# A change to a kernel

A Trainium2 kernel in raw Bass. Each change is traced through the code before it is run; then its result is given, and at the end why.

## The inputs

From the reference program:

~~~python
D_MODEL = 1024
BATCH = 1
SEQ = 512
DEPTH = 2
CHUNK = 64
MIX_WIDTH = D_MODEL
ATT_HEADS = 8
ATT_HEAD_DIM = 64
ATT_WIDTH = ATT_HEADS * ATT_HEAD_DIM
LEFT_CHUNKS = 8
BAND = (LEFT_CHUNKS + 1) * CHUNK
REL_CLIP = 256
RET_HEADS = 4
RET_HEAD_DIM = 128
RET_WIDTH = RET_HEADS * RET_HEAD_DIM
SPLIT_WIDTHS = (ATT_WIDTH, ATT_WIDTH, ATT_WIDTH, ATT_WIDTH,
                RET_WIDTH, RET_WIDTH, RET_WIDTH, RET_WIDTH)
IN_WIDTH = sum(SPLIT_WIDTHS)
EPS = 1e-6
ROPE_BASE = 10000.0
NEG_INF = -1e30
DEPTH_2 = 1
D_MIX = D_MODEL
N_MIXERS = 4
GROUP_W = D_MIX // N_MIXERS
HEAD_DIM = 64
N_HEADS_GROUP = GROUP_W // HEAD_DIM
QK_SCALE = HEAD_DIM ** -0.5
POOL_WINDOWS = (2, 4, 8, 16)
POOL_CH = GROUP_W // len(POOL_WINDOWS)
MAX_WINDOW = 16
RWKV_DECAY_LORA = 64
RWKV_A_LORA = 64
RWKV_GATE_LORA = 128
RWKV_COLS = 3 * GROUP_W + RWKV_DECAY_LORA + RWKV_A_LORA + RWKV_GATE_LORA
RWKV_GN_EPS = 64e-5
GLA_GATE_LORA = 16
GLA_GATE_TAU = 16.0
GLA_COLS = 4 * GROUP_W + GLA_GATE_LORA
def setup_inputs(seed=0):
    out = dict(first_inputs(seed))
    for name, value in second_inputs(seed + 1).items():
        if name != "x":
            out[name + "_2"] = value
    return out
def setup_inputs(seed=0):
    import zlib
    import numpy as np
    out = dict(_drawn_inputs(seed))
    spreads = {}
    factors = {'rel_bias': 6.771,
     'pool_b_2': 8.0,
     'rwkv_w2_2': 2.879,
     'rwkv_k_k_2': 15.825,
     'rwkv_ln_w_2': 2.683,
     'rwkv_ln_b_2': 29.314}
    for name, (base, spread) in spreads.items():
        noise = np.random.default_rng([zlib.crc32(name.encode()), seed]).standard_normal(out[name].shape)
        drawn = base * np.exp(spread * noise) if base else spread * noise
        out[name] = __import__('jax').numpy.asarray(drawn.astype(out[name].dtype))
    for name, factor in factors.items():
        out[name] = (out[name] * factor).astype(out[name].dtype)
    return out
~~~

## The kernel

This version passes the check below. Parts that the changes do not touch are left out, as marked.

~~~python
import itertools
import math
from contextlib import ExitStack
import concourse.bass as bass
import numpy as np
from concourse import mybir
F32 = mybir.dt.float32
F32R = mybir.dt.float32r
I32 = mybir.dt.int32
ALU = mybir.AluOpType
ACT = mybir.ActivationFunctionType
AX_X = mybir.AxisListType.X
# ... lines 13 to 26 left out
G = 256
# ... lines 28 to 38 left out
FFN_NORM, MIX_NORM, LAST_NORM = (2, 4), 3, 6
MID_NORM = FFN_NORM[0]
GAINS = ("gain0", "gain1", "final norm_ffn1", "norm_mix", "norm_ffn2", "final_gain", "norm_final")
NEXT_NORM = {0: 1, 1: MID_NORM, 2: MIX_NORM, 3: 4, 4: LAST_NORM}
BEFORE_NORM = {b: a for a, b in NEXT_NORM.items()}
TIME_BEFORE = {1: 0, 2: 1, MIX_NORM: 2, 4: MIX_NORM, LAST_NORM: 4}
ATT_STEPS = [(j, q) for j in range(ATT_HEADS // 2) for q in range(TT)]
OUT_PIECES = ((0, 2), (2, 4), (4, 6), (6, 7), (7, 8))
# ... lines 47 to 63 left out
for _sem, _names in (
        ("rwkv operands by T", "sigma in,a gate in,gate out,key norm,key turned,bonus in,tokA turned,tokB turned"),
        ("rwkv operands by S", "rwkv tanh,rwkv sigmoid,sigma,a gate,g tok,key squares,key spread,rwkv exps,rwkv fades,bonus,tokA,tokB,"
                               "rwkv own,X preset,XT preset"),
        ("rwkv operands by V", "key floored,key scaled,sigma summed,sigma before,rE,rwkv landed,rwkv mixed"),
        ("inverse by T", "AT product,X product,A_ak product,Gv product,M_rk product,M_rb product,W1 product,"
                         "W2T product,X step,XT step,Pm product"),
        ("inverse by V", "X made,AT,X,XT made,A_ak,M_rk,M_rb,W2T"),
        ("inverse by S", "Pm,Gv,W1")):
    SHARED_BY.update((_name, _sem) for _name in _names.split(","))
class Signals:
    def __init__(self, nc, ctx, known):
        self.nc, self.ctx, self.known = nc, ctx, known
        self.sems, self.count, self.at, self.bank = {}, {}, {}, {}
    def sem(self, name):
        if self.known is None:
            name = "counting"
        if name not in self.sems:
            self.sems[name] = self.ctx.enter_context(self.nc.semaphore(name.replace(" ", "_")))
        return self.sems[name]
    def loads(self, name):
        self.count.setdefault(name, 0)
        return self.sem(name)
    def of(self, name, *key):
        if self.known is None:
            return self.sem(name), 1
        name, value = self.known[(name, *key)]
        return self.sem(name), value
class Engine:
    def __init__(self, e, signals):
        self.e, self.signals, self.last, self.seen = e, signals, None, {}
    def up(self, name, *key, by=1):
        s, sem = self.signals, SHARED_BY.get(name, name)
        s.count[sem] = s.count.get(sem, 0) + by
        s.at[(name, *key)] = self.last = (sem, s.count[sem])
        return s.sem(sem), by
    def mark(self, name, *key):
        if self.last:
            self.signals.at[(name, *key)] = self.last
    def before(self):
        return self.signals.sem(self.last[0]), self.last[1]
    def wait_ge(self, sem, value):
# ... lines 106 to 111 stand in the diff
        product = lambda g: [t["w_tok"][n, g, u] for u in range(4)]
        order += [t["w_rot"][n, f] for f in range(8)] + product(0) + product(1) + product(2)
        order += [t["w_qk"][n, f] for f in QK_ORDER] + [t["w_ag"][n, f] for f in range(4)]
        order += [t["w_out"][n, g, half, pair] for g, half, pair in OUT_STEPS]
    def feed_forward(which):
        units = [t["w_ffn_in"][which, f] for f in range(2 * FT)]
        return units + [t["w_ffn_out"][which, f][:, a:min(a + UNIT, D_FF)]
                        for f in range(KT) for a in range(0, D_FF, UNIT)]
    def mixer_tiles(*tiles):
        return [t["w_mix_f"][f] for f in tiles]
    def mixer_group(g):
        return [t["w_mix_tok"][g, u] for u in range(4)]
    order += feed_forward(0)
    order += mixer_tiles(0, 1)
    order += mixer_tiles(10, 12, 11, 13) + mixer_group(0)
    order += [t["w_mix_ga"]] + mixer_tiles(14, 16, 15, 17)
    values, projections = mixer_group(1), mixer_tiles(*range(2, 10))
    order += values[0:3] + [projections[0], values[3]] + projections[1:]
    order += [t["w_mix_out"][f] for f in range(KT)] + [t["w_mix_out_rwkv"][u] for u in range(2)]
    return order + feed_forward(1)
class Region:
    def __init__(self, nc, names, at, end):
        self.nc, self.names, self.at, self.end = nc, names, -(-at // 32) * 32, end
    def room(self, name, *shape, dt=F32):
        self.names[name] = self.names.get(name, 0) + 1
        size = -(-int(np.prod(shape)) * 4 // 32) * 32
        assert self.at + size <= self.end, (name, self.at + size, self.end)
        h = self.nc.alloc_sbuf_tensor_at(f"sb_{name}_{self.names[name]}", [P, *shape], dt, offset=self.at)
        self.at += size
        return h[(slice(None),) * (1 + len(shape))]
class Memory:
    def __init__(self, nc, ctx):
        names = {}
        region = lambda at, end: Region(nc, names, at, end)
        stay = region(nc.sbuf_base, nc.sbuf_usable_end // 32 * 32)
        end = stay.end
        self.x = stay.room("x", KT, SEQ)
        self.raw = stay.room("raw", RAW, UNIT)
# ... lines 150 to 157 left out
        self.inv_rms = stay.room("inv_rms", SEQ)
        self.inv_rms_t = stay.room("inv_rms_t", TT)
# ... lines 160 to 163 left out
        self.cos, self.sin = stay.room("cos", SEQ), stay.room("sin", SEQ)
        self.weighed_sum, self.inv_mid = self.cos, self.sin
# ... lines 166 to 173 left out
    def layer(self, region, phase_at, end, first):
# ... lines 175 to 186 left out
        m.rot = r.room("rot", 4, SEQ)
# ... lines 188 to 207 left out
    def mixers(self, region, rotary_at, xg_at, phase_at, end):
# ... lines 209 to 211 left out
        m.rows = r.room("rows", 2, G)
        m.lora = r.room("lora", 2, G)
        m.gla_w2 = r.room("gla_w2", G)
# ... lines 215 to 217 left out
        m.y_tok = {name: r.room(f"y_{name}", TT, G) for name in ("hgrn", "rwkv", "gla")}
# ... lines 219 to 247 left out
        kept_at = end - 4 * TT * G
        m.g_tok = region(kept_at, end).room("g_tok", TT, G)
# ... lines 250 to 259 left out
        m.W1 = region(at_AT, kept_at).room("W1", TT, G)
        r = region(y_at, kept_at)
        m.y_high = r.room("y_high", KT, SEQ, dt=F32R)
        m.offset = r.room("offset", TT, G)
# ... lines 264 to 266 left out
        m.U = flat(m.kkE).rearrange("p (a b) -> p a b", b=G)
# ... lines 268 to 301 left out
def over_tiles(ap, n=TT):
    return ap.unsqueeze(1).to_broadcast([P, n, ap.shape[-1]])
# ... lines 304 to 309 left out
    both = bass.AP(left.tensor, left.offset, [list(left.ap[0]), [2 * size, n], [right.offset + size - left.offset, 2],
                                              [1, size]])
# ... lines 312 to 320 left out
def landed(name, t):
    by_vector = name not in ("rg", "v") and (name != "av" or t % 2)
    return name + (" landed by V" if by_vector else " landed by S")
def squares_by(norm):
    return "squares added" if norm == 0 else "squares pooled"
def tensor_engine(e, s, mem, units):
    p, of, bank = Engine(e, s), s.of, s.bank
    banks, x = mem.banks, mem.x
    emptied, held, turn, used = [None] * BANKS, set(), [0], [0]
    def take(key, freed_by):
        i = turn[0] % BANKS
        while i in held:
            turn[0] += 1
            i = turn[0] % BANKS
        turn[0] += 1
        if emptied[i]:
            p.wait_ge(*of(*emptied[i]))
        bank[key], emptied[i] = i, freed_by
        return i
# ... lines 340 to 396 left out
                    a = (mem.xg_high[:, k, blk(t)], mem.xg_low[:, k, blk(t)])
                    last = three_passes(banks[i][:, :], a, (high[:, c], low[:, c]), k == 0, k == KT - 1)
                    step += 1
                    if step == 8:
                        last.then_inc(*p.up("weights used", n))
                    elif step % (8 // pieces) == 0:
                        yield
            if u < KT // 2 - 1:
                yield
        p.mark(name, key)
        for i in out:
            held.discard(i)
        yield
    def rms_norm(n):
        rms_sums(n)
        rms_spread(n)
    def rms_sums(n):
        p.wait_ge(*of(squares_by(n), n, KT - 1))
        i = take(("rms", n), ("rms root", n))
        for t in range(TT):
            e.matmul(banks[i][:, t:t + 1], mem.square_sum[:, blk(t)], mem.ones[:, 0:1], start=True,
                     stop=True).then_inc(*p.up("rms", n))
    def spread(i, column, *signal):
        for t in range(TT):
            made = e.matmul(banks[i][:, blk(t)], column[:, t:t + 1].to_broadcast([P, P]), mem.ident, start=True, stop=True)
        made.then_inc(*p.up(*signal))
    def rms_spread(n):
        i = take(("rms spread", n), ("rms ready", n))
        p.wait_ge(*of("rms side", n))
        spread(i, mem.inv_rms_t, "rms spread", n)
    def last_norm():
        n = LAST_NORM
        i = take(("rms", n), None)
        sums = ((("squares pooled", n, KT - 2), mem.square_sum), (("square", n, KT - 1), mem.square[:, (KT - 1) % 2, :]))
        for k, (made, squares) in enumerate(sums):
            p.wait_ge(*of(*made))
            for t in range(TT):
                last = e.matmul(banks[i][:, t:t + 1], squares[:, blk(t)], mem.ones[:, 0:1], start=k == 0 and t == 0,
                                stop=k == 1, skip_group_check=True)
        last.then_inc(*p.up("rms", n))
        i = take(("rms spread", n), None)
        p.wait_ge(*of("rms side", n))
        spread(i, mem.inv_rms_t, "rms spread", n)
    def mid_sums():
        n = MID_NORM
        p.wait_ge(*of("squares pooled", n, KT - 1))
        p.wait_ge(*of("squares weighed", KT - 1))
        i = take(("rms", n), ("mid scaled",))
        for k, sums in enumerate((mem.square_sum, mem.weighed_sum)):
            for t in range(TT):
                at = 4 * k + t
                e.matmul(banks[i][:, at:at + 1], sums[:, blk(t)], mem.ones[:, 0:1], start=True,
                         stop=True).then_inc(*p.up("rms", n))
    def mid_spread():
        i = take(("mid spread",), ("mid ready",))
        p.wait_ge(*of("mid scaled"))
        spread(i, mem.mid_roots[:, 0, :], "mid spread")
        i = take(("rms spread", MID_NORM), ("rms ready", MID_NORM))
        p.wait_ge(*of("rms side", MID_NORM))
        spread(i, mem.inv_rms_t, "rms spread", MID_NORM)
    def output_product(n, n_units, k_tiles, rhs, made):
        for f in range(KT):
            feature_major(("out", n, f), ("out added", n, f), n_units, k_tiles, rhs, made)
    def xg_low(n):
        return lambda k: ("xg low", n, k)
    def layer(n):
        m = mem.layers[n]
        p.mark("TensorE at", "layer", n)
        def projected(name, f, *freed_by):
            feature_major((name, n, f), freed_by, 1, KT, xg, xg_low(n))
        for f in range(8):
            name = "rq" if f < 4 else "rk"
            projected(name, f % 4, "rotated", n, name, f % 4 // 2)
            if f == 2:
                rms_sums(n)
            elif f == 3:
                rms_spread(n)
        for _ in token_major("rv", n, 1, n):
            pass
        def ret_scores(pair, j):
            width = (TT - j) * P
            out = [banks[take(("ret scores", n, 2 * pair + k, j), ("decayed", n, 2 * pair + k, j))][:, 0:width]
                   for k in range(2)]
# ... lines 480 to 488 left out
        def ret_values(h):
            i = take(("ret values", n, h), ("ret normed", n, h))
# ... lines 491 to 542 left out
        def turn_inverses(j):
            i = take(("inverses", n, j), ("inverse rows", n, j))
            p.wait_ge(*of("inverses spread", n, j))
# ... lines 546 to 608 left out
    def keep_busy(n):
        i = take(("unread", turn[0]), None)
        for _ in range(n):
            e.matmul(banks[i][:, :], mem.ones, mem.inv_rms, start=True, stop=True)
    def mixers():
# ... lines 614 to 619 left out
        rms_norm(n)
# ... lines 621 to 626 left out
        def linear_attention(name, fill):
# ... lines 628 to 638 left out
            def scores(n):
                size, x2 = ORDER[n], m.E2[n % 2]
                p.wait_ge(*of("factors", name, n))
                if size <= 64:
                    two = [take(("pairs", name, n, k), ("pairs taken", name, n, k)) for k in range(2)]
                    for g in range(2):
                        for t in range(TT):
                            for k, i in enumerate(two):
                                et, at = x2[64 * k:64 * k + 64, g, blk(t)], g * G + t * 64
# ... lines 648 to 676 left out
            for half in range(2):
# ... lines 678 to 681 left out
                for t in (2 * half, 2 * half + 1):
                    for h in HEADS:
# ... lines 684 to 691 left out
                        at = (t % 2) * G + h * 64
# ... lines 693 to 722 left out
        def operand_steps():
# ... lines 724 to 736 left out
            for half in range(2):
                i = take(("gate out", half), ("g tok", half))
                p.wait_ge(*of("rwkv sigmoid"))
                for j in range(2):
                    group(banks[i][:, j * G:(j + 1) * G], [(m.mixed[:, 7, blk(2 * half + j)], m.lora[:, 1, :])],
                          "gate out", half)
            for f in range(2):
                i = take(("key turned", f), ("key scaled", f))
                p.wait_ge(*of("key spread"))
# ... lines 746 to 769 left out
    def inverse(m):
# ... lines 771 to 815 left out
        def side_products():
            for two in HEAD_PAIRS:
                gram("A_ak", two, m.kI, m.kkE)
                yield
                for h in two:
                    v_cols = slice(G + h * 64, G + (h + 1) * 64)
# ... lines 822 to 874 left out
    def recurrence(m):
# ... lines 876 to 899 left out
        for c in range(n_chunks):
# ... lines 901 to 918 left out
            if c < n_chunks - 1:
                i = take(("S step", c), ("S", c + 1))
                p.wait_ge(*of("U", c))
                for f in range(2):
                    lo, hi = blk(f), slice(G + f * P, G + (f + 1) * P)
                    group(banks[i][:, lo], [(m.tokA[r, t, hi], m.tokB[r, t, hi]),
                                            (m.tokB[r, t, lo], m.U[r, t, lo])], "S step", c)
            if c % 2 == 1:
                p.wait_ge(*of("U", c))
                p.wait_ge(*of("M_rb", 3))
                for h in HEADS:
                    v_cols, o_cols = slice(G + h * 64, G + (h + 1) * 64), slice(h * 64, (h + 1) * 64)
# ... lines 931 to 971 left out
def vector_engine(e, s, mem, units):
    v, of, x = Engine(e, s), s.of, mem.x
    done, used = [0], [0]
    def bank(*key):
        return mem.banks[s.bank[key]]
    def tt(out, a, b, op, *signal):
        v.wait_ge(*v.before())
        e.tensor_tensor(out, a, b, op).then_inc(*v.up(*signal))
# ... lines 980 to 998 left out
    STEP = ("VectorE step",)
    def fence(*key):
        v.mark("VectorE at", *key)
        for name in ("TensorE at", "ScalarE at", "GpSimdE at"):
            if s.known and (name, *key) in s.known:
                v.wait_ge(*of(name, *key))
    def split_through(end):
        while done[0] < min(end, len(units)):
            n = done[0]
            done[0] += 1
            width, slot = units[n].shape[-1], n % SPLIT
            v.wait_ge(*of("weights high", n))
            tt(mem.w_low[:, slot, 0:width], mem.raw[:, n % RAW, 0:width],
               mem.w_high[:, slot, 0:width].bitcast(F32), ALU.subtract, "weights split", n)
    def use(n=1):
        for _ in range(n):
            split_through(used[0] + SPLIT)
            used[0] += 1
    def xg_low(norm, f):
        v.wait_ge(*of("xg high", norm, f))
        stt(mem.xg_low[:, f, :], x[:, f, :], mem.col(GAINS[norm], f), mem.xg_high[:, f, :].bitcast(F32),
            ALU.mult, ALU.subtract, "xg low", norm, f)
    def sum_squares(norm):
        split_through(used[0] + SPLIT)
        for f in range(1, KT):
            v.wait_ge(*of("square", norm, f))
            tt(mem.square_sum, mem.square_sum, mem.square[:, f % 2, :], ALU.add, "squares added", norm, f)
    def rms_norm(n):
        v.mark("VectorE at norm", n)
        v.wait_ge(*of("rms root", n))
        recip(mem.inv_rms_t, mem.inv_rms_t, "rms side", n)
    def weigh(f):
        v.wait_ge(*of("square", LAST_NORM, f))
        ts(x[:, f, :], x[:, f, :], mem.col(GAINS[LAST_NORM], f), None, ALU.mult, ALU.bypass, *STEP)
    def last_norm():
        n = LAST_NORM
        weigh(KT - 1)
        v.wait_ge(*of("rms root", n))
# ... lines 1037 to 1043 stand in the diff
    def weigh_square(f):
        v.wait_ge(*of("square", MID_NORM, f))
        if f:
            stt(mem.weighed_sum, mem.square[:, f % 2, :], mem.mid_weight[:, f:f + 1], mem.weighed_sum, ALU.mult,
                ALU.add, "squares weighed", f)
        else:
            ts(mem.weighed_sum, mem.square_sum, mem.mid_weight[:, 0:1], None, ALU.mult, ALU.bypass,
               "squares weighed", 0)
    def mid_norm():
        n, (inv_mid, squares, inv_ffn) = MID_NORM, (mem.mid_roots[:, k, :] for k in range(3))
        v.mark("VectorE at norm", n)
        v.wait_ge(*of("mid root"))
        recip(inv_mid, inv_mid, *STEP)
        tt(squares, inv_mid, inv_mid, ALU.mult, *STEP)
        tt(squares, bank("rms", n)[:, TT:2 * TT], squares, ALU.mult, "mid scaled")
        v.wait_ge(*of("rms root", n))
        recip(inv_ffn, inv_ffn, *STEP)
        tt(mem.inv_rms_t, inv_mid, inv_ffn, ALU.mult, "rms side", n)
    def layers_normed(f):
        v.wait_ge(*of("mid ready"))
        stt(x[:, f, :], x[:, f, :], mem.col("final_gain", f), mem.inv_mid, ALU.mult, ALU.mult, *STEP)
    def rounded_low(low, value, high, *key):
        v.wait_ge(*of("y high", *key))
        tt(low, value, high.bitcast(F32), ALU.subtract, "y low", *key)
    def added(n, f, factor):
        v.wait_ge(*of("out", n, f))
        stt(x[:, f, :], bank("out", n, f)[:, :], factor, x[:, f, :], ALU.mult, ALU.add, "out added", n, f)
    def output_product(n, n_units, factor):
        for f in range(KT):
            use(n_units)
            added(n, f, factor)
            if NEXT_NORM[n] != LAST_NORM:
                xg_low(NEXT_NORM[n], f)
            elif f:
                weigh(f - 1)
    def rotary_tables():
        m = mem.layers[0]
        TWO_PI = 2 * math.pi
        part1 = 6.28125
        part2 = round((TWO_PI - part1) * 2 ** 21) / 2 ** 21
        part3 = TWO_PI - part1 - part2
        v.wait_ge(*v.before())
        e.tensor_copy(m.pos_f, m.positions).then_inc(*v.up(*STEP))
        ts(m.angle, m.pos_f, mem.col("inv_freq", 0), None, ALU.mult, ALU.bypass, *STEP)
        ts(m.turns, m.angle, 1.0 / TWO_PI, ROUND, ALU.mult, ALU.add, *STEP)
        ts(m.turns, m.turns, ROUND, None, ALU.subtract, ALU.bypass, *STEP)
        for part in (part1, part2, part3):
            stt(m.angle, m.turns, -part, m.angle, ALU.mult, ALU.add, *STEP)
        ts(m.angle, m.angle, math.pi * (1 - 1e-7), -math.pi * (1 - 1e-7), ALU.min, ALU.max, "angle")
# ... lines 1093 to 1103 stand in the diff
            tt(t1, bank(*a)[:, :], cos, ALU.mult, *STEP)
            v.wait_ge(*of(*b))
            tt(t2, bank(*b)[:, :], sin, ALU.mult, *STEP)
            tt(out[:, 2 * pair, :], t1, t2, ALU.subtract, *STEP)
            tt(t1, bank(*b)[:, :], cos, ALU.mult, *STEP)
            tt(t2, bank(*a)[:, :], sin, ALU.mult, *STEP)
            tt(out[:, 2 * pair + 1, :], t1, t2, ALU.add, "rotated", n, name, pair)
        use()
        v.wait_ge(*of("rms ready", n))
        v.wait_ge(*of("rotary"))
        tt(cos, mem.cos, mem.inv_rms, ALU.mult, *STEP)
        tt(sin, mem.sin, mem.inv_rms, ALU.mult, *STEP)
        for name in ("rq", "rk"):
            for pair in range(2):
                rotate(name, pair)
                use()
        def product(name, pieces):
            for u in range(KT // 2):
                use()
                for piece in range(pieces):
                    if u == KT // 2 - 1 and piece == pieces - 1:
                        for t in range(TT):
                            if landed(name, t) == name + " landed by V":
                                v.wait_ge(*of(name, n))
                                ts(m.tok[name][:, t, :], bank(name, n, t)[:, :], mem.inv_rms_t[:, t:t + 1], None,
                                   ALU.mult, ALU.bypass, landed(name, t), n, t)
                    yield
        for _ in product("rv", 1):
            pass
        offs = [0, 512, 896, 1152]
        def ret_scores(pair, j):
            width = (TT - j) * P
            v.wait_ge(s.loads("decays"), 16 * (n + 1))
            for h in (2 * pair, 2 * pair + 1):
                v.wait_ge(*of("ret scores", n, h, j))
                tt(m.att[:, h, offs[j]:offs[j] + width], bank("ret scores", n, h, j)[:, 0:width],
                   m.decays[:, h, 0:width], ALU.mult, "decayed", n, h, j)
        def ret_inverse(h):
# ... lines 1142 to 1150 left out
        def queries(f):
            out = m.qT[:, f, :] if f < 4 else m.kT[:, f - 4, :]
            v.wait_ge(*of("qk", n, f))
            stt(out, bank("qk", n, f)[:, :], -ATT_DIM ** -0.5 if f < 4 else 1.0, mem.inv_rms, ALU.mult, ALU.mult,
# ... lines 1155 to 1163 left out
        def filler():
# ... lines 1165 to 1169 left out
            for f in range(4):
# ... lines 1171 to 1173 left out
                tt(m.feat["ag"][:, f, :], bank("ag", n, f)[:, :], mem.inv_rms, ALU.mult, "ag scaled", n, f)
# ... lines 1175 to 1240 left out
    def feed_forward(w):
# ... lines 1242 to 1244 left out
        (mid_norm() if n == MID_NORM else rms_norm(n))
        for f in range(FT):
# ... lines 1247 to 1251 left out
            v.wait_ge(*of("rms ready", n))
            tt(m.gate[:, b, :], bank("gate", w, f)[:, :], mem.inv_rms, ALU.mult, "gate scaled", w, f)
            v.wait_ge(*of("up", w, f))
            tt(m.up[:, b, :], bank("up", w, f)[:, :], mem.inv_rms, ALU.mult, "up scaled", w, f)
# ... lines 1256 to 1260 left out
    def mixers():
# ... lines 1262 to 1264 left out
        rms_norm(n)
        memset(m.p_in[:, :, 0:m.pad], 0.0, *STEP)
        tt(small[:, 168:170], mem.columns("pool_b"), mem.columns("pool_scale"), ALU.mult, "pool shift")
        v.wait_ge(*of("rms ready", n))
        for f in range(2):
            v.wait_ge(*of("pool in", f))
            tt(m.p_in[:, f, m.pad:], bank("pool in", f)[:, :], mem.inv_rms, ALU.mult, "pool in landed", f)
        def linear_attention(name, fill, mix):
# ... lines 1273 to 1304 left out
            for h in HEADS:
                v.wait_ge(*of("near product", name, h))
                tt(tiles(m.near[:, near_slot(h), :]), tiles(bank("near", name, h)[:, :]), over_tiles(mem.ident), ALU.mult,
# ... lines 1308 to 1331 left out
            def finish():
                squares = groups_of(flat(k2 if name == "hgrn" else mem.square), G)
                v.wait_ge(*of("mixed landed", name, 1))
                tt(squares, y, y, ALU.mult, *STEP)
                width = G if name == "hgrn" else 64
                n_norms = TT * G // width
# ... lines 1338 to 1344 left out
                tt(y, y, v2[:, :, G:], ALU.mult, "y made", name)
# ... lines 1346 to 1360 left out
        for f in range(2):
            use()
            v.wait_ge(*of("hgrn q", f))
            tt(q2[:, f, :], bank("hgrn q", f)[:, :], mem.inv_rms, ALU.mult, "hgrn q landed", f)
            use()
            v.wait_ge(*of("hgrn k", f))
            tt(k2[:, f, :], bank("hgrn k", f)[:, :], mem.inv_rms, ALU.mult, "hgrn k landed", f)
# ... lines 1368 to 1376 left out
        def gla_steps():
# ... lines 1378 to 1380 left out
            tt(m.ga[0:16, :], bank("gla a", 0)[0:16, :], mem.inv_rms[0:16, :], ALU.mult, "gla a landed")
# ... lines 1382 to 1385 left out
            for f in range(2):
                use()
                v.wait_ge(*of("gla q", f))
                stt(q2[:, f, :], bank("gla q", f)[:, :], 0.125, mem.inv_rms, ALU.mult, ALU.mult, "gla q landed", f)
# ... lines 1390 to 1392 left out
                tt(k2[:, f, :], bank("gla k", f)[:, :], mem.inv_rms, ALU.mult, "gla k landed", f)
# ... lines 1394 to 1407 left out
        def rwkv_steps():
            for f in range(8):
# ... lines 1410 to 1414 left out
                tt(shifted, bank("rwkv", f)[:, :], mem.inv_rms, ALU.mult, "rwkv landed", f)
# ... lines 1416 to 1472 left out
    def inverse(m, finish_gla):
        fence("inverse")
        def masked(what, out, h, mask):
            v.wait_ge(*of(what + " product", h))
            tt(chunks(out), chunks(bank(what, h)[:, 0:TT * CHUNK]), over_tiles(mask), ALU.mult, what, h)
        def first_pairs(what, ap, h, mask, *signal):
            v.wait_ge(*of(what + " product", h))
            v.wait_ge(*v.before())
            e.copy_predicated(chunks(ap), over_tiles(mask).bitcast(I32),
# ... lines 1482 to 1525 left out
    def recurrence(m):
# ... lines 1527 to 1549 left out
        def finish_tile(t):
# ... lines 1551 to 1563 left out
            v.wait_ge(*of("gate ready"))
# ... lines 1565 to 1568 left out
            rounded_low(m.y_low[part], tiles(bank("turned y", "rwkv", t)[:, 0:G]), m.y_high[part], "rwkv", t)
# ... lines 1570 to 1572 left out
        for c in range(n_chunks):
            t, r = c // 2, slice(64 * (c % 2), 64 * (c % 2) + 64)
            if c:
                v.wait_ge(*of("carried", c))
                tt(m.U[r, t, :], bank("carried", c)[r, 0:G], m.W1[r, t, :], ALU.add, "U", c)
            next(filler)
            if c < n_chunks - 1:
                v.wait_ge(*of("S step", c))
                tt(m.S1, tiles(bank("S step", c)[:, 0:G]), m.S, ALU.add, *STEP)
# ... lines 1582 to 1622 left out
def scalar_engine(e, s, mem, units, t):
    a, of, x = Engine(e, s), s.of, mem.x
    done, used = [0], [0]
    def bank(*key):
        return mem.banks[s.bank[key]]
    def act(out, in_, *signal, func=ACT.Identity, scale=1.0, bias=0.0, accum=None):
        if a.last:
            a.wait_ge(*a.before())
        e.activation(out, in_, func, bias=bias, scale=scale, accum_out=accum).then_inc(*a.up(*signal))
# ... lines 1632 to 1641 left out
            width = units[n].shape[-1]
            a.wait_ge(s.loads(f"weights {n % RAW}"), 16 * (n // RAW + 1))
            if n >= SPLIT:
                a.wait_ge(*of("weights used", n - SPLIT))
            act(mem.w_high[:, n % SPLIT, 0:width], mem.raw[:, n % RAW, 0:width], "weights high", n)
    def use(n=1):
        for _ in range(n):
            split_through(used[0] + SPLIT)
            used[0] += 1
    def x_made(norm, f):
        if norm == 0:
            a.wait_ge(s.loads(f"x load {f}"), 16)
        else:
            a.wait_ge(*of("out added", BEFORE_NORM[norm], f))
    def xg_high(norm, f):
        x_made(norm, f)
        if norm:
            a.wait_ge(*of("xg read", norm - 1))
        if norm == MID_NORM:
            a.wait_ge(*of("mid gain"))
        act(mem.xg_high[:, f, :], x[:, f, :], "xg high", norm, f, scale=mem.col(GAINS[norm], f))
    def square(norm, f):
        before = TIME_BEFORE.get(norm)
        x_made(norm, f)
        if before is not None:
            if f == 0:
                a.wait_ge(*of("rms", before))
            elif f == 1:
                a.wait_ge(*of(squares_by(before), before, KT - 1))
            if f == 2 or before == MID_NORM:
                a.wait_ge(*of("rms spread", before))
        if f > 2:
            a.wait_ge(*of(squares_by(norm), norm, f - 2))
            if norm == MID_NORM:
                a.wait_ge(*of("squares weighed", f - 2))
        act(mem.square[:, f % 2, :] if f else mem.square_sum, x[:, f, :], "square", norm, f, func=ACT.Square)
    def sum_squares(norm):
# ... lines 1679 to 1690 stand in the diff
        a.wait_ge(*of("VectorE at norm", n))
        act(inv_mid, bank("rms", n)[:, 0:TT], "mid root", func=ACT.Sqrt, scale=1.0 / D, bias=EPS)
        a.wait_ge(*of("mid scaled"))
        act(inv_ffn, squares, "rms root", n, func=ACT.Sqrt, scale=1.0 / D, bias=EPS)
        a.wait_ge(*of("rms spread", n))
        act(mem.inv_rms, bank("rms spread", n)[:, :], "rms ready", n)
        a.wait_ge(*of("mid spread"))
        act(mem.inv_mid, bank("mid spread")[:, :], "mid ready")
    def added(n, f):
        if NEXT_NORM[n] != LAST_NORM:
            xg_high(NEXT_NORM[n], f)
        square(NEXT_NORM[n], f)
    def last_root():
# ... lines 1704 to 1709 stand in the diff
        for f in range(KT):
            use(n_units)
            added(n, f)
    def rotary_tables():
        m = mem.layers[0]
        a.wait_ge(*of("angle"))
        act(mem.sin, m.angle, *STEP, func=ACT.Sin)
        act(m.turns, m.angle, *STEP, func=ACT.Abs)
        act(mem.cos, m.turns, "rotary", func=ACT.Sin, scale=-1.0, bias=math.pi / 2)
    def layer(n):
# ... lines 1720 to 1728 stand in the diff
                use()
                for piece in range(pieces):
                    if u == KT // 2 - 1 and piece == pieces - 1:
                        for i in range(TT):
                            if landed(name, i) == name + " landed by S":
                                a.wait_ge(*of(name, n))
                                a.wait_ge(*of("rms side", n))
                                act(m.tok[name][:, i, :], bank(name, n, i)[:, :], landed(name, i), n, i,
                                    scale=mem.inv_rms_t[:, i:i + 1],
                                    func=ACT.Silu if name == "rg" else ACT.Identity)
                    yield
        for _ in product("rv", 1):
            pass
        def ret_values(h):
            stat = 64 + 12 * h
            ss, root, inv = (small[:, stat + 4 * k:stat + 4 * k + 4] for k in range(3))
            values = bank("ret values", n, h)
            a.wait_ge(*of("ret values", n, h))
            for q in range(TT):
                act(mem.square[:, 1, blk(q)], values[:, blk(q)], *STEP, func=ACT.Square, accum=ss[:, q:q + 1])
            act(root, ss, "ret root", n, h, func=ACT.Sqrt, scale=1.0 / RET_DIM, bias=EPS)
            a.wait_ge(*of("ret inverse", n, h))
            for q in range(TT):
                act(m.tok["rv"][:, q, blk(h)], values[:, blk(q)], "ret normed", n, h, scale=inv[:, q:q + 1])
        beside = itertools.chain(product("rg", 2), product("av", 1))
        for kind, *at in RET_STEPS:
            next(beside)
            if kind == "v":
                ret_values(*at)
        for _ in beside:
            pass
        use(2)
        def turn_output(i):
            part = (slice(None), slice(None), blk(i))
            a.wait_ge(*of("turned y", n, i))
            act(m.ret_high[part], tiles(bank("turned y", n, i)[:, :]), "ret high", n, i)
        def filler():
# ... lines 1766 to 1789 left out
        def spread_inverses(j):
# ... lines 1791 to 1794 left out
            act(heads(m.inverse), small[:, at:at + 8].unsqueeze(2).to_broadcast([P, 8, 64]), "inverses spread", n, j)
# ... lines 1796 to 1837 left out
    def feed_forward(w):
# ... lines 1839 to 1841 left out
        (mid_norm() if n == MID_NORM else rms_norm(n))
# ... lines 1843 to 1850 left out
    def mixers():
# ... lines 1852 to 1854 left out
        rms_norm(n)
        def linear_attention(name, fill):
# ... lines 1857 to 1891 left out
            for half in range(2):
                a.wait_ge(*of("mixed", name, half))
                act(m.y_tok[name][:, 2 * half:2 * half + 2, :], groups_of(bank("mixed", name, half)[:, :], G),
                    "mixed landed", name, half, scale=0.125 if name == "hgrn" else 1.0)
            def finish():
                width = G if name == "hgrn" else 64
                ms = small[:, 128:128 + TT * G // width]
# ... lines 1899 to 1901 left out
        def bend_gate(name):
            gate = m.operands[name][3][:, :, G:]
            a.wait_ge(*of(landed("v", TT - 1), name, TT - 1))
            act(gate, gate, "gate bent", name, func=ACT.Sigmoid if name == "hgrn" else ACT.Silu)
        def value_steps(name):
            for u in range(KT // 2):
                use()
                if u == KT // 2 - 1:
                    a.wait_ge(*of("v", name))
                    for i in range(TT):
                        act(m.operands[name][3][:, i, :], bank("v", name, i)[:, :], "v landed by S", name, i,
                            scale=mem.inv_rms_t[:, i:i + 1])
# ... lines 1914 to 1970 left out
        def operand_steps():
# ... lines 1972 to 1984 left out
            act(heads(flat(m.kI)), small[:, 176:192].unsqueeze(2).to_broadcast([P, 16, 64]), "key spread")
            yield
            for half in range(2):
                a.wait_ge(*of("gate out", half))
                act(m.g_tok[:, 2 * half:2 * half + 2, :], groups_of(bank("gate out", half)[:, :], G),
# ... lines 1990 to 2012 left out
        def preset(name, out, behind):
            a.wait_ge(*(of(behind, "gla", len(ORDER) - 1) if name == "X" else of(behind, "gla", 1)))
            for h in HEADS:
                act(chunks(out[:, h, :]), over_tiles(mem.table("chunk_ident")), name + " preset")
# ... lines 2017 to 2060 left out
    def recurrence(m):
# ... lines 2062 to 2079 left out
        def tile_high(i):
            part = (slice(None), slice(6, 8), blk(i))
            a.wait_ge(*of("turned y", "rwkv", i))
            act(m.y_high[part], tiles(bank("turned y", "rwkv", i)[:, 0:G]), "y high", "rwkv", i)
        filler = output_parts()
        n_chunks = SEQ // CHUNK
        for c in range(n_chunks):
            if c < n_chunks - 1:
                if c >= 2:
                    a.wait_ge(*of("S", c - 1))
                for f in range(2):
                    act(m.fades[c % 2][:, f, :], mem.table("same_head"), "faded", c,
                        scale=m.eB[:, f, 64 * c + 63:64 * c + 64])
            next(filler)
            i = c // 2
            if c % 2 == 1:
                a.wait_ge(*of("rwkv out", i))
                act(m.y_tok["rwkv"][:, i, :], bank("rwkv out", i)[:, 0:G], "rwkv out landed", i)
            else:
                if i >= 2:
                    tile_high(i - 2)
                if i >= 1:
                    tile_root(i - 1)
            next(filler)
        tile_high(TT - 2)
        tile_root(TT - 1)
        for _ in filler:
            pass
        tile_high(TT - 1)
        for f in range(KT):
            if f % 4 == 0:
                use()
            xg_high(NEXT_NORM[MIX_NORM], f)
            square(NEXT_NORM[MIX_NORM], f)
    a.wait_ge(*of("ones"))
    act(mem.small[:, 250:251], mem.ones[:, 0:1], *STEP)
    for f in range(KT):
        e.dma_start(x[:, f, :], t["xT"][:, f, :]).then_inc(s.loads(f"x load {f}"), 16)
    a.wait_ge(s.loads("columns"), 16)
    split_through(1)
    for f in range(KT):
        xg_high(0, f)
    sum_squares(0)
    layer(0)
    layer(1)
    feed_forward(0)
    mixers()
# ... lines 2127 to 2133 stand in the diff
    STEP = ("GpSimdE step",)
    def tt(out, a, b, op, *signal):
        if g.last:
            g.wait_ge(*g.before())
        e.tensor_tensor(out, a, b, op).then_inc(*g.up(*signal))
    def fence(*key):
        g.mark("GpSimdE at", *key)
        for name in ("TensorE at", "VectorE at", "ScalarE at"):
            if s.known and (name, *key) in s.known:
                g.wait_ge(*of(name, *key))
    def pool_squares(norm):
        for f in range(1, KT - (norm == LAST_NORM)):
            g.wait_ge(*of("square", norm, f))
            if norm == MID_NORM and f == 1:
                g.wait_ge(*of("squares weighed", 0))
            tt(mem.square_sum, mem.square_sum, mem.square[:, f % 2, :], ALU.add, "squares pooled", norm, f)
    def layer(n):
        m = mem.layers[n]
        fence("layer", n)
        g.wait_ge(*of("rms ready", n))
        if n == 0:
            g.wait_ge(*of("rotary"))
        e.dma_start(m.decays, t["decays"]).then_inc(s.loads("decays"), 16)
        def load_strip(h):
            slot = s.loads(f"strip {h % 4}")
            e.dma_start(m.strips[:, h % 4, :], t["strips"][n, h]).then_inc(slot, 16)
            g.wait_ge(slot, 16 * (2 * n + h // 4 + 1))
            e.memset(m.strips[0:64, h % 4, 448:512], NEG_INF).then_inc(*g.up("strip", n, h))
        g.wait_ge(*of("rotated", n, "rk", 1))
        for h in range(4):
            load_strip(h)
        gate = m.tok["rg"]
        for i in range(TT):
            g.wait_ge(*of(landed("rg", i), n, i))
            g.wait_ge(*of("ret normed", n, RET_HEADS - 1))
            tt(gate[:, i, :], gate[:, i, :], m.tok["rv"][:, i, :], ALU.mult, "ret gated", n, i)
        for h in range(4, 8):
            g.wait_ge(*of("biased", n, h - 4, TT - 1))
# ... lines 2172 to 2196 left out
        g.wait_ge(*of("key floored"))
        tt(norms, norms, root, ALU.pow, "key inverse")
        inverse(m)
        recurrence(m)
    def inverse(m):
        fence("inverse")
        def below(size, h):
            tt(chunks(m.CT[:, h % 2, :]), chunks(m.AT[:, h, :]), over_tiles(mem.chunk_pairs(size)), ALU.mult,
               "below", size, h)
        for h in range(2):
            g.wait_ge(*of("AT", h))
            below(2, h)
        for size in (2, 4, 8, 16, 32):
            for h in HEADS:
                g.wait_ge(*of("Pm product", size, h))
                if h < 2:
                    g.wait_ge(*of("AT", h + 2))
                    below(size, h + 2)
                elif size < 32:
                    below(2 * size, h - 2)
        bonus = mem.small[:, 112:128]
        g.wait_ge(*of("y made", "gla"))
        g.wait_ge(*of("tokB", TT - 1))
        g.wait_ge(*of("bonus"))
        for i in range(TT):
            tt(heads(m.offset[:, i, :]), heads(m.tokB[:, i, G:]),
               bonus[:, 4 * i:4 * i + 4].unsqueeze(2).to_broadcast([P, 4, 64]), ALU.mult, *STEP)
        tt(m.offset, m.offset, over_tiles(m.rows[:, 1, :]), ALU.add, *STEP)
        tt(m.offset, m.offset, m.g_tok, ALU.mult, *STEP)
        tt(m.g_tok, m.g_tok, over_tiles(m.rows[:, 0, :]), ALU.mult, "gate ready")
    def recurrence(m):
        fence("recurrence")
        pool_squares(NEXT_NORM[MIX_NORM])
    e.dma_start(mem.shared, t["shared"]).then_inc(s.loads("shared tables"), 16)
    e.dma_start(mem.layers[0].positions, t["positions"]).then_inc(s.loads("shared tables"), 16)
    layer(0)
    layer(1)
# ... lines 2234 to 2239 stand in the diff
        if n >= RAW:
            q.wait_ge(*of("weights split", n - RAW))
        e.dma_start(mem.raw[:, n % RAW, 0:units[n].shape[-1]], units[n]).then_inc(s.loads(f"weights {n % RAW}"), 16)
    load_unit(0)
    e.dma_start(mem.cols, t["cols"]).then_inc(s.loads("columns"), 16)
    q.wait_ge(s.loads("x load 1"), 16)
    load_unit(1)
    q.wait_ge(s.loads(f"x load {KT // 2}"), 16)
# ... lines 2248 to 2254 stand in the diff
    with ExitStack() as ctx:
        values, names = known or (None, ())
        s = Signals(nc, ctx, values)
        for name in names:
            s.sem(name)
        mem, units = Memory(nc, ctx), unit_order(t)
        block = ctx.enter_context(nc.Block())
        block.tensor(lambda e: tensor_engine(e, s, mem, units))
        block.vector(lambda e: vector_engine(e, s, mem, units))
        block.scalar(lambda e: scalar_engine(e, s, mem, units, t))
        block.gpsimd(lambda e: gpsimd_engine(e, s, mem, t))
        block.sync(lambda e: sync_engine(e, s, mem, units, t))
    return s.at, list(s.count)
def constants():
    f32 = np.float32
    shared = np.zeros((P, N_SHARED), f32)
    shared[:, 0:128] = np.eye(P)
    lin = np.linspace(0.0, 1.0, RET_DIM // 2, dtype=f32)
    inv_freq = np.tile((f32(1.0) / np.power(f32(10000.0), lin)).astype(f32), 2)
    j, i = np.arange(P)[:, None], np.arange(SEQ)[None, :]
    decays = np.zeros((P, RET_HEADS, SEQ), f32)
    for h in range(RET_HEADS):
        log_g = np.log1p(-(2.0 ** (-5.0 - h)))
        decays[:, h] = np.where(i // CHUNK >= j // CHUNK, RET_DIM ** -0.5 * np.exp(np.abs(i - j) * log_g), 0)
    r, c = np.arange(P)[:, None], np.arange(P)[None, :]
    mixer = np.zeros((P, N_MIXER), f32)
    def put(name, a):
        at, n = MIXER[name]
        mixer[:, at:at + n] = a.reshape(a.shape[0], n)
    put("same_head", (r // 64 == c // 64).astype(f32))
    row, col = r % CHUNK, np.arange(CHUNK)[None, :]
    put("before", (row < col).astype(f32))
    put("upto", (row <= col).astype(f32))
    pair = lambda m, s, t: ((s // (2 * m) == t // (2 * m)) & (s // m % 2 == 0) & (t // m % 2 == 1))
    put("pairs", np.stack([pair(m, r, c) for m in LEVELS], 1).astype(f32))
    put("pairs_ts", pair(1, col, row).astype(f32))
    put("chunk_pairs", np.stack([pair(m, row, col) for m in LEVELS[1:]], 1).astype(f32))
# ... lines 2292 to 2297 left out
def layouts(inputs):
# ... lines 2299 to 2341 left out
    out["rows"] = np.stack([np.broadcast_to(a[k][0], (P, G)) for k in
# ... lines 2343 to 2361 left out
~~~

## The check

Each version is built for the chip and then run in the instruction-level simulator with its race detector on. The run must end, and the outputs must be finite and agree with the reference within bounds. A version can fail by a data race, a semaphore race, a deadlock, NaN or inf, wrong values, a read of memory that it has not written, or a refusal by the build. The simulator fills memory that was never written with NaN and refuses most reads of bytes that still belong to an earlier tile. The race detector takes semaphore waits and drains, with what follows from them, as order. Queue order serves between TensorE's matmuls and transposes, except in the row-tile case below; on another engine it does not order a compute instruction's write after an earlier compute instruction's read, whatever the distance. It also counts as data races, when nothing orders them, two engines on one PSUM bank and 32-partition quadrant, reads included; two matmuls from different row tiles of one tiling mode into one bank and quadrant; and two Pool instructions in which different Q7 cores both read or both write the same 16 partitions, the cores being counted from each operand's start partition. A wait on an engine's compute instruction covers its earlier compute instructions. Most reads of SBUF or PSUM bytes last written under another tensor's name are refused, padding included.

## Change 1, to the kernel above

~~~diff
--- before.py
+++ after.py
@@ -106,6 +106,9 @@
         if value > self.seen.get(sem.name, 0):
             self.seen[sem.name] = value
             self.e.wait_ge(sem, value)
+SHARED_PIECE = 4
+def normed(f):
+    return "normed by G" if f == SHARED_PIECE else "normed"
 def unit_order(t):
     order = []
     for n in range(2):
@@ -1037,7 +1040,8 @@
         recip(mem.inv_rms_t, mem.inv_rms_t, "rms side", n)
         v.wait_ge(*of("rms spread", n))
         for a, b in OUT_PIECES:
-            tt(x[:, a:b, :], x[:, a:b, :], over_tiles(bank("rms spread", n)[:, :], b - a), ALU.mult, "normed", a)
+            if a != SHARED_PIECE:
+                tt(x[:, a:b, :], x[:, a:b, :], over_tiles(bank("rms spread", n)[:, :], b - a), ALU.mult, "normed", a)
     def mid_columns():
         tt(mem.mid_gain, mem.columns("final_gain"), mem.columns("norm_ffn1"), ALU.mult, "mid gain")
         tt(mem.mid_weight, mem.columns("final_gain"), mem.columns("final_gain"), ALU.mult, *STEP)
@@ -1093,11 +1097,13 @@
     def layer(n):
         m, small = mem.layers[n], mem.small
         fence("layer", n)
-        use(3)
-        rms_norm(n)
-        cos, sin, t1, t2 = (m.rot[:, k, :] for k in range(4))
+        use(3 if n else 1)
         if n == 0:
             rotary_tables()
+        rms_norm(n)
+        if n == 0:
+            use(2)
+        cos, sin, t1, t2 = (m.rot[:, k, :] for k in range(4))
         def rotate(name, pair):
             out, a, b = m.feat[name], (name, n, 2 * pair), (name, n, 2 * pair + 1)
             v.wait_ge(*of(*a))
@@ -1679,12 +1685,16 @@
         split_through(used[0] + SPLIT)
         for f in range(KT):
             square(norm, f)
-    def rms_norm(n):
+    def rms_root(n):
         a.wait_ge(*of("rms", n))
         a.wait_ge(*of("VectorE at norm", n))
         act(mem.inv_rms_t, bank("rms", n)[:, 0:TT], "rms root", n, func=ACT.Sqrt, scale=1.0 / D, bias=EPS)
+    def rms_ready(n):
         a.wait_ge(*of("rms spread", n))
         act(mem.inv_rms, bank("rms spread", n)[:, :], "rms ready", n)
+    def rms_norm(n):
+        rms_root(n)
+        rms_ready(n)
     def mid_norm():
         n, (inv_mid, squares, inv_ffn) = MID_NORM, (mem.mid_roots[:, k, :] for k in range(3))
         a.wait_ge(*of("rms", n))
@@ -1704,6 +1714,8 @@
         n = LAST_NORM
         a.wait_ge(*of("rms", n))
         act(mem.inv_rms_t, bank("rms", n)[:, 0:TT], "rms root", n, func=ACT.Sqrt, scale=1.0 / D, bias=EPS)
+        a.wait_ge(*of("rms spread", n))
+        act(mem.inv_rms, bank("rms spread", n)[:, :], "rms ready", n)
     def output_product(n, n_units):
         if NEXT_NORM[n] == LAST_NORM:
             act(mem.small[:, 250:251], mem.ones[:, 0:1], *STEP, func=ACT.Sqrt)
@@ -1720,9 +1732,10 @@
         m, small = mem.layers[n], mem.small
         fence("layer", n)
         use(3)
-        rms_norm(n)
+        rms_root(n)
         if n == 0:
             rotary_tables()
+        rms_ready(n)
         use(5)
         def product(name, pieces):
             for u in range(KT // 2):
@@ -2127,7 +2140,7 @@
     feed_forward(1)
     last_root()
     for f, end in OUT_PIECES[1::2]:
-        a.wait_ge(*of("normed", f))
+        a.wait_ge(*of(normed(f), f))
         e.dma_start(t["outT"][:, f:end, :], x[:, f:end, :]).then_inc(s.loads("out stored"), 16)
 def gpsimd_engine(e, s, mem, t):
     g, of = Engine(e, s), s.of
@@ -2234,6 +2247,10 @@
     feed_forward(0)
     mixers()
     feed_forward(1)
+    g.wait_ge(*of("rms ready", LAST_NORM))
+    for a, b in OUT_PIECES:
+        if a == SHARED_PIECE:
+            tt(mem.x[:, a:b, :], mem.x[:, a:b, :], over_tiles(mem.inv_rms, b - a), ALU.mult, "normed by G", a)
 def sync_engine(e, s, mem, units, t):
     q, of, x = Engine(e, s), s.of, mem.x
     def load_unit(n):
@@ -2248,7 +2265,7 @@
     for n in range(2, len(units)):
         load_unit(n)
     for f, end in OUT_PIECES[0::2]:
-        q.wait_ge(*of("normed", f))
+        q.wait_ge(*of(normed(f), f))
         e.dma_start(t["outT"][:, f:end, :], x[:, f:end, :]).then_inc(s.loads("out stored"), 16)
     q.wait_ge(s.loads("out stored"), 16 * len(OUT_PIECES))
 def build(nc, t, known):
~~~

### Trace

1. The hunks in order.
- H1: adds `SHARED_PIECE = 4` and `normed(f)`, which gives the signal name "normed by G" for f = 4.
- H2: VectorE `last_norm` skips piece (4, 6) of `x`. It still reads PSUM `bank("rms spread", 6)` for the other four pieces.
- H3: VectorE `layer(0)` becomes `use(1)`, `rotary_tables()`, `rms_norm(0)`, `use(2)`. Touches "angle", "rms side", "VectorE at norm", "weights split".
- H4: ScalarE `rms_norm` is split into `rms_root` and `rms_ready`, same order.
- H5: ScalarE `last_root` gains a read of `bank("rms spread", 6)` into `mem.inv_rms`, signal ("rms ready", 6).
- H6: ScalarE `layer` places `rotary_tables()` between `rms_root` and `rms_ready`.
- H7, H9: the output DMAs wait on `normed(f)`.
- H8: GpSimdE waits for ("rms ready", 6), then multiplies `x[:, 4:6, :]` by `mem.inv_rms`, signal "normed by G".

2. H1, H7, H9. ScalarE stores `OUT_PIECES[1::2]` = (2,4), (6,7), both still named "normed". SyncE stores `OUT_PIECES[0::2]` = (0,2), (4,6), (7,8). For f = 4 it waits on ("normed by G", 4), which H8 raises once. Every waited key has a producer, and "out stored" still reaches 16 × 5 = 80.

3. H4. `rms_norm` calls both halves in the old order, so `feed_forward` and `mixers` emit the same instructions.

4. H5 with H2, the producer. TensorE `last_norm`: `i = take(("rms spread", n), None)`, then `spread(i, mem.inv_rms_t, "rms spread", n)`. This fills one bank with four matmuls of 128 columns on all 128 partitions, and the last increments ("rms spread", 6). For the other norms the call is `take(("rms spread", n), ("rms ready", n))`, and in the printed lines only ScalarE reads that bank. In the passing version only VectorE reads the bank of norm 6.

5. The two readers after the change.
- VectorE: `v.wait_ge(*of("rms spread", n))`, then `tt(x[:, a:b, :], x[:, a:b, :], over_tiles(bank("rms spread", n)[:, :], b - a), ...)` for a = 0, 2, 6, 7. Each reads the whole bank, partitions 0 to 127.
- ScalarE: `a.wait_ge(*of("rms spread", n))`, then `act(mem.inv_rms, bank("rms spread", n)[:, :], "rms ready", n)`. It reads the same bank, 512 columns, partitions 0 to 127.

6. Does anything order the ScalarE read before the VectorE reads? VectorE's waits in `last_norm` are `weigh(7)` on ("square", 6, 7), ("rms root", 6), ("rms spread", 6), and `v.before()` inside `tt`, which is its own previous signal. The newest ScalarE instruction covered is the Sqrt "rms root". The new activation comes after that one, and a wait covers only earlier instructions. VectorE never waits on ("rms ready", 6). TensorE does not either, since `freed_by` is `None` and the bank's write precedes both reads.

7. Does anything order them the other way? Ahead of the new activation ScalarE waits on ("rms", 6), ("rms spread", 6) and `a.before()`. Through TensorE's `p.wait_ge(*of("rms side", n))` the spread signal carries VectorE's history up to the `recip`, which precedes the four multiplies. ScalarE's first wait on "normed" is `of(normed(2), 2)` in the closing loop, after `last_root()`. So the activation and VectorE's trip a = 0 are released by the same increment, with no edge between them. The later trips a = 2, 6, 7 are likewise unordered against it.

8. Two reads of unchanged data: is that a fault? The Trainium skill, "PSUM — Partial Sum Buffer", states that two different engines on one bank and 32-partition quadrant at once raise a collision error, ScalarE read against VectorE read included, and that colliding readers mostly get wrong data. The check counts two engines on one bank and quadrant as a data race, reads included. Both accesses span all four quadrants of one bank. Finding: a PSUM bank conflict with no ordering on any schedule.

9. H5, the write of `mem.inv_rms`. Earlier readers are VectorE's `tt(m.gate[:, b, :], ..., mem.inv_rms, ...)` and `tt(m.up...)` in `feed_forward(1)`. They precede the `recip` "rms side", which the spread waits on, so ("rms spread", 6) covers them. TensorE's `keep_busy` reads `mem.inv_rms` too. Its call sites are left out.

10. H8. Operands are `mem.x` and `mem.inv_rms`, both SBUF from partition 0, so GpSimdE touches no PSUM and each core stays on its own 16 partitions. Writers of `x[:, 4:6, :]` are `weigh(4)` and `weigh(5)`, in `output_product` at f = 5 and 6, ahead of `recip`. The chain is "rms side" → "rms spread" → "rms ready" → `g.wait_ge`, so both are covered. ScalarE's `square(6, 4)` and `square(6, 5)` precede "rms ready" on the same engine. VectorE no longer touches the piece. `mem.inv_rms` is written under its own name just before. Closed by `g.wait_ge(*of("rms ready", LAST_NORM))`.

11. H3 and H6, deadlock in layer 0?
- VectorE order: splits for `use(1)`, "angle", mark, wait "rms root", "rms side", `use(2)`.
- ScalarE order: `use(3)`, wait ("rms", 0), wait "VectorE at norm" (now the "angle" signal), root, wait "angle", three activations, wait "rms spread".
- TensorE runs `rms_sums(0)` after projection f = 2, which needs units 0 to 2 split.
- VectorE's `sum_squares` and `use(1)` split through `0 + SPLIT` units before it blocks on the root. If SPLIT ≥ 3, units 0 to 2 are split and the root follows. `rms_spread` comes after f = 3 and needs unit 3, which `use(2)` supplies after "rms side": it splits through `1 + SPLIT` and `2 + SPLIT`.
- ScalarE's `use(3)` reaches unit `SPLIT + 1`, waiting on "weights used" 0 and 1, and on loads that need ("weights split", n − RAW).
- SPLIT and RAW are left out, so the cycle for SPLIT < 3, or through the raw slots, cannot be shown.

12. H3 and H6, data. "angle" is raised before VectorE's wait on "rms root", and ScalarE's Sin waits on `of("angle")`. VectorE still waits on "rms ready" and "rotary" before reading `mem.cos`, `mem.sin` and `mem.inv_rms`. The total of `use` calls stays 3. The position copy now runs earlier. The printed `rotary_tables` holds no wait on "shared tables", and the line that waits for that load is left out. For n = 1 the order is unchanged on both engines.

13. Weighing. The reordering of layer 0 would be met first in time, but the printed lines show no cycle and no open access there, and SPLIT, RAW and the positions wait are unseen. The conflict of steps 5 to 8 is fully printed and holds on every schedule: ScalarE and VectorE both read the ("rms spread", 6) bank after the same signal, with nothing between them. The forecast is a data race on that PSUM bank at the last norm.

Verdict before the run: it fails with a data race (chance of passing: 6 in 100).

### Result

The version failed with a data race.

~~~text
PsumBankConflict: PSUM bank conflict (core 0): DVE READ(bank7) and the earlier Activation READ(bank7) both use PSUM bank 7, partitions 0-31, and nothing orders them: the earlier instruction is Activation instruction #894 and engine DVE is only synchronized with Activation instructions through #893.
Prior Instruction I-15214 : ACT Activation wait:S[rms_root]>=6 out=[dt.float32@sb_inv_rms_1_58_set:[[512, 128], [1, 512]]] in=[dt.float32@bank7_set:[[512, 128], [1, 512]], 0, 1, 0] func=ActivationFunctionType.Identity  update:S[rms_ready]++1
Current Instruction I-12350 : DVE TensorTensor wait:S[rms_side]>=6 out=[dt.float32@sb_x_1_49_set:[[4096, 128], [1, 1024]]] in=[dt.float32@sb_x_1_49_set:[[4096, 128], [1, 1024]], dt.float32@bank7_set:[[512, 128], [0, 2], [1, 512]]] op=AluOpType.mult  update:S[normed]++1
~~~

## Trying a fix

Steps 5 to 8 found this: Activation #894, `rms_ready`, reads bank7 beside VectorE's a = 0 multiply, `normed`, and DVE is ordered only through #893. The repair must order all four multiplies after `rms ready`; one wait does so, and GpSimdE keeps its piece.

~~~diff
--- before.py
+++ after.py
@@ -1039,5 +1039,5 @@
         v.wait_ge(*of("rms root", n))
         recip(mem.inv_rms_t, mem.inv_rms_t, "rms side", n)
-        v.wait_ge(*of("rms spread", n))
+        v.wait_ge(*of("rms ready", n))
         for a, b in OUT_PIECES:
             if a != SHARED_PIECE:
~~~

ScalarE waits for `rms spread` before its copy, so `rms ready` carries both TensorE's writes and the copy's read to VectorE. ScalarE never waits for `normed` before that copy, so no cycle arises. GpSimdE reads SBUF and writes only piece 4, behind the same signal. The run had already reached the last norm, which makes a layer 0 deadlock unlikely. A hidden race in the unprinted lines or in the final stores remains a small risk. Chance of passing: 93 in 100.

The patched version passed the check.

The run confirms that a wait on "rms ready" orders VectorE's reads of the bank after ScalarE's; the patched version was not run on a chip. The patch cures the fault. That order was not the only repair: a ScalarE wait on the last "normed" signal before its copy would also separate the two readers, untested here. The patch gives up the overlap of ScalarE's copy with VectorE's multiplies, while GpSimdE keeps its piece beside them. With the same wait, VectorE could instead read `mem.inv_rms` in `last_norm`, untested here. The layer 0 hunks passed only together with the rest.

## Why change 1 failed

The rule is in the check and in the Trainium skill, "PSUM — Partial Sum Buffer": two engines may not use one PSUM bank and 32-partition quadrant unordered, reads included. VectorE's multiplies also stand in the passing kernel, where they were safe as the bank's only printed readers.

A chip would likely give wrong data too: that page reports a collision error and mostly wrong data for overlapping readers, and one increment releases both.

The trace in hindsight. Steps 6 to 8 decided it and hold.

Step 11 rested on the unprinted SPLIT and RAW, step 12 on the unprinted wait for the positions load, and step 9 on the unprinted call sites of `keep_busy`. The failing run had already reached the last norm, so layer 0 did not deadlock. The patched version differs from it only in VectorE's wait, and the layer 0 reordering, the GpSimdE piece and the write of `mem.inv_rms` pass the check with it. No second fault showed.

To carry over. When a change adds an access, a read included, to a PSUM bank that another engine uses, check that something orders the two accesses, or that they lie in different banks or in different 32-partition quadrants; waiting on the same TensorE signal orders neither of two readers against the other.
